# A change to a kernel

A Trainium2 kernel in Tile. Each change is traced through the code before it is run; then its result is given, and at the end why.

## The inputs

From the reference program:

~~~python
D_MODEL = 1024
BATCH = 1
SEQ = 512
DEPTH = 2
DEC_BATCH = 8
DEC_SEQ = 16
PAST_LEN = 128
CHUNK = 64
N_META = 16
D_MIX = D_MODEL
DQK = 64
DVA = 2 * DQK
W_A = D_MIX // 2
H_A = W_A // DVA
C_CONV = D_MIX // 4
CONV_W = 31
DK_C = 64
DV_C = 64
H_C = (D_MIX // 4) // DV_C
D_FF = 2816
FFN_CONV_W = 3
N_BUCKETS = 32
MAX_DIST = 128
Q_BLOCK = 128
REC_BLOCK = 16
EPS = 1e-6
NEG = -1e30
IN_SIZES = (H_A * 2 * DQK, H_A * 2 * DQK, W_A, 2 * C_CONV, H_C * DK_C, H_C * DV_C, H_C * DK_C, H_C * DV_C)
IN_COLS = sum(IN_SIZES)
kernel_name = "hymba_diffattn_conformer_hgrn2_stream"
_drawn_inputs = setup_inputs
def setup_inputs(seed: int = 0) -> dict:
    key = jax.random.key(seed)
    ks = jax.random.split(key, 40)
    def nrm(k, shape, s):
        return jax.random.normal(k, shape, jnp.float32) * s
    return {
        'x_prompt': nrm(ks[0], (BATCH, SEQ, D_MODEL), 1.0),
        'x_sample': nrm(ks[1], (DEC_BATCH, DEC_SEQ, D_MODEL), 1.0),
        'cache_k': nrm(ks[2], (DEPTH, DEC_BATCH, PAST_LEN, H_A, 2, DQK), 1.0),
        'cache_v': nrm(ks[3], (DEPTH, DEC_BATCH, PAST_LEN, H_A, DVA), 1.0),
        'state_conv': nrm(ks[4], (DEPTH, DEC_BATCH, CONV_W - 1, C_CONV), 0.5),
        'state_hgrn': nrm(ks[5], (DEPTH, DEC_BATCH, H_C, DK_C, DV_C), 0.3),
        'state_ffn': nrm(ks[6], (DEPTH, DEC_BATCH, FFN_CONV_W - 1, D_FF), 0.7),
        'meta_tokens': nrm(ks[7], (N_META, D_MODEL), 1.0),
        'rel_bias': nrm(ks[8], (N_BUCKETS, H_A), 0.5),
        'g_mix': 1.0 + nrm(ks[9], (DEPTH, D_MODEL), 0.02),
        'w_in': nrm(ks[10], (DEPTH, D_MODEL, IN_COLS), D_MODEL ** -0.5),
        'g_q': 1.0 + nrm(ks[11], (DEPTH, DQK), 0.02),
        'g_k': 1.0 + nrm(ks[12], (DEPTH, DQK), 0.02),
        'lam_q1': nrm(ks[13], (DEPTH, DQK), 0.1),
        'lam_k1': nrm(ks[14], (DEPTH, DQK), 0.1),
        'lam_q2': nrm(ks[15], (DEPTH, DQK), 0.1),
        'lam_k2': nrm(ks[16], (DEPTH, DQK), 0.1),
        'g_diff': 1.0 + nrm(ks[17], (DEPTH, W_A), 0.02),
        'conv_w': nrm(ks[18], (DEPTH, CONV_W, C_CONV), CONV_W ** -0.5),
        'conv_b': nrm(ks[19], (DEPTH, C_CONV), 0.02),
        'ln_g': 1.0 + nrm(ks[20], (DEPTH, C_CONV), 0.02),
        'ln_b': nrm(ks[21], (DEPTH, C_CONV), 0.02),
        'lb_logits': nrm(ks[22], (DEPTH, H_C * DK_C), 0.5),
        'g_hgrn': 1.0 + nrm(ks[23], (DEPTH, H_C * DV_C), 0.02),
        'w_out': nrm(ks[24], (DEPTH, D_MIX, D_MODEL), D_MIX ** -0.5),
        'g_ffn': 1.0 + nrm(ks[25], (DEPTH, D_MODEL), 0.02),
        'w_up': nrm(ks[26], (DEPTH, D_MODEL, 2 * D_FF), D_MODEL ** -0.5),
        'ffn_conv_w': nrm(ks[27], (DEPTH, FFN_CONV_W, D_FF), FFN_CONV_W ** -0.5),
        'ffn_conv_b': nrm(ks[28], (DEPTH, D_FF), 0.02),
        'w_down': nrm(ks[29], (DEPTH, D_FF, D_MODEL), D_FF ** -0.5),
        'g_final': 1.0 + nrm(ks[30], (D_MODEL,), 0.02),
    }
def setup_inputs(seed=0):
    import zlib
    import numpy as np
    out = dict(_drawn_inputs(seed))
    spreads = {}
    factors = {'g_q': 3.919,
     'g_k': 2.912,
     'g_diff': 4.077,
     'conv_b': 3.295,
     'ln_g': 6.049,
     'ln_b': 6.304,
     'g_hgrn': 7.573,
     'ffn_conv_b': 4.15,
     'g_final': 2.77}
    for name, (base, spread) in spreads.items():
        noise = np.random.default_rng([zlib.crc32(name.encode()), seed]).standard_normal(out[name].shape)
        drawn = base * np.exp(spread * noise) if base else spread * noise
        out[name] = __import__('jax').numpy.asarray(drawn.astype(out[name].dtype))
    for name, factor in factors.items():
        out[name] = (out[name] * factor).astype(out[name].dtype)
    return out
~~~

## The kernel

This version passes the check below. Parts that the changes do not touch are left out, as marked.

~~~python
import math
from contextlib import ExitStack
import numpy as np
import concourse.bass as bass
import concourse.tile as tile
from concourse import mybir
from concourse._compat import with_exitstack
F32 = mybir.dt.float32
F32R = mybir.dt.float32r
I32 = mybir.dt.int32
AF = mybir.ActivationFunctionType
ALU = mybir.AluOpType
AX = mybir.AxisListType
D = 1024
NM = 16
TP = 528
NS = 8
SL = 16
T = 656
HC = 328
PAST = 128
DFF = 2816
NFF = 22
CW = 31
EPS = 1e-6
NEG = -1e30
LS = 656
NSLOT = 53
NPOOL = 8
TPS = 2
NU = 3
FE = 2
FE2 = 2
NR = 3
QES = (0, 0)
NPG = 2
FFN = "V1 G2 V2 S0 G3 D0 V3 G4 V4 G5 V5 S1 G6 D1 V6 G7 V7 G8 V8 G9 V9 S2 G10 V10 S3 D2"
FR = 12
BK = 24
ORDER = "k0 q0 v0 z0 i0 c0 b0 a0 b1 a1 k1 q1 v1 z1 i1 c1 k2 q2 v2 g0 g1 k3 q3 v3"
NW = 4
PARTS = ((0, 6), (6, 6), (12, 6), (18, 4))
CA, CB, CC = ((0, 328), (328, 656)), ((12, 334), (334, 656)), ((16, 336), (336, 656))
NE = 7
LEVELS = (1, 2, 4, 8, 16, 32, 64)
KORD = [4, 5, 6, 7, 0, 1, 2, 3]
COLS, NCOL = {}, 0
for _n, _w in (("id", 128), ("b64", 128), ("g_mix", 16), ("g_ffn", 16), ("g_fin", 8), ("g_hgrn", 4), ("ln_g", 4),
               ("g_q", 2), ("g_k", 2), ("g_diff", 8), ("ln_b", 4), ("conv_b", 4), ("lb", 4), ("ffn_b", 44), ("cvw", 124),
               ("fcw", 132), ("mk", 6 * 64), ("sm", 8), ("sel", 96), ("own", 24), ("cm", 2)):
    COLS[_n] = (NCOL, _w)
    NCOL += _w
NGAIN = 52
def constants():
# ... lines 55 to 68 left out
    n = np.arange(24)
    cst["own"] = (3 * (n // 8) + s3[:, None] == n % 8) & (s3[:, None] < 3)
    cst["cm"] = np.stack([c == 0, c == 1], axis=1)
    rel = np.arange(LS) - 527
# ... lines 73 to 78 left out
def pack(x):
    x = {k: np.asarray(v) for k, v in x.items()}
    cst, onehot = constants()
    def ch(a):
        return a.reshape(-1, 128).T
    small = dict(cst)
    for nm, src in (("g_mix", "g_mix"), ("g_ffn", "g_ffn"), ("g_fin", "g_final"), ("g_hgrn", "g_hgrn"), ("ln_g", "ln_g"),
                    ("g_diff", "g_diff"), ("ln_b", "ln_b"), ("conv_b", "conv_b"), ("lb", "lb_logits"),
                    ("ffn_b", "ffn_conv_b"), ("cvw", "conv_w"), ("fcw", "ffn_conv_w")):
        small[nm] = ch(x[src])
    small["g_q"] = np.concatenate([x["g_q"].T, x["g_q"].T])
    small["g_k"] = np.concatenate([x["g_k"].T, x["g_k"].T])
# ... lines 91 to 99 left out
    def blk(w, order=None):
        l, k, n = w.shape
        w = w.reshape(l, k // 128, 128, n // 128, 128)
        if order is not None:
            w = w[:, order]
        return w.transpose(0, 3, 2, 1, 4).reshape(l, n // 128, 128, k)
# ... lines 106 to 110 left out
OUTS = [("y", (8, 128, T - NM)), ("k", (2, 4, 128, T)), ("v", (2, 4, 128, T)), ("conv", (2, 2, 128, 270)),
        ("hgrn_p", (2, 2, 128, 64)), ("hgrn_s", (2, 2, 128, NS * 64)), ("ffn", (2, 128, NFF * 18))]
def unpack(r):
    y = r["y"].reshape(D, T - NM).T
    k = r["k"].transpose(0, 3, 1, 2).reshape(2, T, 4, 2, 64)
    v = r["v"].transpose(0, 3, 1, 2)
    conv = r["conv"].reshape(2, 256, 9, 30).transpose(0, 2, 3, 1)
    hp = r["hgrn_p"].reshape(2, 1, 4, 64, 64)
    hs = r["hgrn_s"].reshape(2, 4, 64, NS, 64).transpose(0, 3, 1, 2, 4)
    ffn = r["ffn"].reshape(2, 128, NFF, 9, 2).transpose(0, 3, 4, 2, 1).reshape(2, 9, 2, DFF)
    out = (y[:TP - NM].reshape(1, 512, D), y[TP - NM:].reshape(NS, SL, D),
           k[:, :TP].reshape(2, 1, TP, 4, 2, 64), v[:, :TP].reshape(2, 1, TP, 4, 128), conv[:, :1], hp, ffn[:, :1],
           k[:, TP:].reshape(2, NS, SL, 4, 2, 64), v[:, TP:].reshape(2, NS, SL, 4, 128), conv[:, 1:], hs, ffn[:, 1:])
    return tuple(np.ascontiguousarray(a) for a in out)
def dims(ap, *d, off=0):
    return bass.AP(ap.tensor, ap.offset + off, [list(ap.ap[0])] + [list(x) for x in d])
@with_exitstack
def trunk_kernel(ctx: ExitStack, tc: tile.TileContext, i: dict, o: dict, depth: int = 2):
    nc = tc.nc
    ctx.enter_context(nc.allow_non_contiguous_dma(reason="head and state slices"))
    const = ctx.enter_context(tc.tile_pool(name="const", bufs=1))
    wraw = ctx.enter_context(tc.tile_pool(name="wraw", bufs=NR))
    wsp = ctx.enter_context(tc.tile_pool(name="wsp", bufs=NW))
    wcb = ctx.enter_context(tc.tile_pool(name="wcb", bufs=NU))
    slots = ctx.enter_context(tc.tile_pool(name="slots", bufs=NSLOT))
    evs = ctx.enter_context(tc.tile_pool(name="evs", bufs=NE))
    small = ctx.enter_context(tc.tile_pool(name="small", bufs=8))
    psd = ctx.enter_context(tc.tile_pool(name="psd", bufs=3, space=bass.MemoryType.PSUM))
    psb = ctx.enter_context(tc.tile_pool(name="psb", bufs=5, space=bass.MemoryType.PSUM))
    V, A, G, PE = nc.vector, nc.scalar, nc.gpsimd, nc.tensor
    def S(name, dt=F32):
        return slots.tile([128, T], dt, tag="S", name=name)
    def SE(name):
        return evs.tile([128, 674], F32, tag="E", name=name)
    def PB(name):
        return psb.tile([128, 512], F32, tag="b", name=name)
    def PD(name):
        return psd.tile([128, 512], F32, tag="d", name=name)
    QE = [(A.copy, V.tensor_copy, G.tensor_copy)[n] for n in QES]
    HV = [slice(0, HC), slice(HC, T)]
    cst = const.tile([128, NCOL], F32, name="cst")
    xs = [S(f"x{m}") for m in range(8)]
    xdr = tc.dram_tile([8, 128, T], F32, name="x_scr")
    def sm_(name):
        c, w = COLS[name]
        return cst[:, c:c + w]
    ident, b64 = sm_("id"), sm_("b64")
    def mask(n):
        c = COLS["mk"][0] + (n - 1) * 64
        return cst[:, c:c + 64]
    onesd = const.tile([128, 3, 128], F32, name="onesd")
    for n, val in enumerate((1.0 / D, 1.0 / 128, 1.0 / 256)):
        G.memset(onesd[:, n], val)
    epsb = const.tile([128, 1], F32, name="epsb")
    G.memset(epsb, EPS)
    warm = const.tile([128, 1], F32, name="warm")
    A.activation(out=warm, in_=epsb, func=AF.Square)
    g0 = COLS["g_mix"][0]
    gs = cst[:, g0:g0 + NGAIN]
    nc.sync.dma_start(out=gs, in_=i["cst"][:, g0:g0 + NGAIN])
    V.tensor_scalar(out=gs, in0=gs, scalar1=-0.5, scalar2=None, op0=ALU.mult)
    def par(name, k):
        c = COLS[name][0] + k
        return cst[:, c:c + 1]
    cvw = sm_("cvw")
    fcw = sm_("fcw").rearrange("p (l n) -> p l n", l=2)
    neglam = const.tile([128, 2], F32, name="neglam")
    cvec = const.tile([128, 2], F32, name="cvec")
    lb = const.tile([128, 2, 2], F32, name="lb")
    omlb = const.tile([128, 2, 2], F32, name="omlb")
    gdl = const.tile([128, 8], F32, name="gdl")
    BS8 = const.tile([96, 4, 144], F32, name="BS8")
    scr = tc.dram_tile([4, 128, LS], F32, name="bias_scr")
    def setup():
# ... lines 185 to 192 left out
        lsum = const.tile([128, 2, 2], F32, name="lsum")
        V.tensor_reduce(out=lsum, in_=lprod, op=ALU.add, axis=AX.X)
        lexp = const.tile([128, 2, 2], F32, name="lexp")
        A.activation(out=lexp, in_=lsum, func=AF.Exp)
        V.tensor_tensor(out=neglam, in0=lexp[:, 1], in1=lexp[:, 0], op=ALU.subtract)
        for l in range(2):
            V.tensor_scalar(out=neglam[:, l:l + 1], in0=neglam[:, l:l + 1],
# ... lines 200 to 203 left out
        lbe = const.tile([128, 2, 2], F32, name="lbe")
        lbt = const.tile([128, 2], F32, name="lbt")
        lbl = sm_("lb").rearrange("p (l t) -> p l t", l=2)
        V.tensor_tensor(out=lbt, in0=lbl[:, 0], in1=lbl[:, 1], op=ALU.max)
        for l in range(2):
            V.tensor_tensor(out=lbe[:, l], in0=lbl[:, l], in1=lbt, op=ALU.subtract)
        A.activation(out=lbe, in_=lbe, func=AF.Exp)
        V.tensor_tensor(out=lbt, in0=lbe[:, 0], in1=lbe[:, 1], op=ALU.add)
        V.reciprocal(out=lbt, in_=lbt)
        V.memset(lb[:, 0], 0.0)
        V.tensor_tensor(out=lb[:, 1], in0=lbe[:, 1], in1=lbt, op=ALU.mult)
        V.tensor_scalar(out=omlb, in0=lb, scalar1=-1.0, scalar2=1.0, op0=ALU.mult, op1=ALU.add)
        for l in range(2):
            V.tensor_scalar(out=gdl[:, 4 * l:4 * l + 4], in0=sm_("g_diff")[:, 4 * l:4 * l + 4],
                            scalar1=-0.5 * (1.0 - (0.8 - 0.6 * math.exp(-0.3 * l))), scalar2=None, op0=ALU.mult)
        relb = const.tile([32, 4], F32, name="relb")
        nc.sync.dma_start(out=relb, in_=i["rel_bias"])
        oh = S("oh")
        nc.sync.dma_start(out=oh[:32, :LS], in_=i["onehot"])
        rb = S("rb")
        V.tensor_scalar(out=rb[:32, :4], in0=relb, scalar1=8.0, scalar2=None, op0=ALU.mult)
        fs = S("fs")
        for c in range(2):
            ps = PB(f"bps{c}")
            PE.matmul(ps[:4, :HC], lhsT=rb[:32, :4], rhs=oh[:32, HV[c]], start=True, stop=True)
            A.copy(fs[:4, HV[c]], ps[:4, :HC])
        nc.sync.dma_start(out=scr, in_=dims(fs[:4], (0, 128), (1, LS)))
        for s3 in range(3):
            for c in range(2):
                r0 = 32 * s3 + 16 * c
                nc.sync.dma_start(out=BS8[r0:r0 + 16],
                                  in_=bass.AP(scr.tensor, scr.offset + 399, [[LS - 1, 16], [128 * LS, 4], [1, 144]]))
    qx = [const.tile([128, 9, 2, 16], F32, name=f"qx{n}") for n in range(2)]
    for t in qx:
        G.memset(t, 0.0)
    GPW = 2 + TP + NS * 18
    def norm_r(ones, srcs, nm, cc=CA):
        r = S(f"r_{nm}")
        t = S(f"rt_{nm}")
        for c, (a, b) in enumerate(cc):
            ps = PB(f"np_{nm}{c}")
            n = b - a
            for j, s in enumerate(srcs):
                PE.matmul(ps[:, :n], lhsT=ones, rhs=s[:, a:b], start=j == 0, stop=j == len(srcs) - 1)
            A.activation(out=r[:, a:b], in_=ps[:, :n], func=AF.Abs_reciprocal_sqrt, bias=epsb, scale=1.0)
            A.activation(out=t[:, a:b], in_=r[:, a:b], func=AF.Square)
            V.scalar_tensor_tensor(out=t[:, a:b], in0=ps[:, :n], scalar=EPS, in1=t[:, a:b], op0=ALU.add, op1=ALU.mult)
        a, b = cc[0][0], cc[-1][1]
        V.scalar_tensor_tensor(out=r[:, a:b], in0=t[:, a:b], scalar=-3.0, in1=r[:, a:b], op0=ALU.add, op1=ALU.mult)
        return r
    def split(src, g, nm, a=0):
        hi = S(f"hi_{nm}", F32R)
        lo = S(f"lo_{nm}", F32R)
        if g is None:
            A.copy(hi[:, a:T], src[:, a:T])
            V.tensor_tensor(out=lo[:, a:T], in0=src[:, a:T], in1=hi[:, a:T].bitcast(F32), op=ALU.subtract)
        else:
            A.activation(out=hi[:, a:T], in_=src[:, a:T], func=AF.Identity, scale=g)
            V.scalar_tensor_tensor(out=lo[:, a:T], in0=src[:, a:T], scalar=g, in1=hi[:, a:T].bitcast(F32), op0=ALU.mult,
                                   op1=ALU.subtract)
        return hi, lo
    def w_load(w, k0, kt, parts=None):
        raw = wraw.tile([128, 8, 128], F32, tag="raw", name="raw")
        for a, b in parts or ((0, kt),):
            nc.sync.dma_start(out=raw[:, a:b], in_=w[:, (k0 + a) * 128:(k0 + b) * 128].rearrange("p (k n) -> p k n", n=128))
        return raw
    def w_split(raw, kt, a=0):
        half = 4 if kt in (4, 8) else 3
        units = []
        while a < kt:
            n = min(half, kt - a)
            hi = wsp.tile([128, 4, 128], F32R, tag="whi", name="whi")
            lo = wsp.tile([128, 4, 128], F32R, tag="wlo", name="wlo")
            A.copy(hi[:, :n], raw[:, a:a + n])
            V.tensor_tensor(out=lo[:, :n], in0=raw[:, a:a + n], in1=hi[:, :n].bitcast(F32), op=ALU.subtract)
            units += [(hi, lo, m) for m in range(n)]
            a += n
        return units
    def weights(w, k0, kt):
        return w_split(w_load(w, k0, kt), kt)
    def mm3(ps, unit, rr, ab, first, last):
        whi, wlo, n = unit
        hi, lo = rr
        a, b = ab
        for j, (ww, r) in enumerate(((whi, hi), (whi, lo), (wlo, hi))):
            PE.matmul(ps[:, :b - a], lhsT=ww[:, n], rhs=r[:, a:b], start=first and j == 0, stop=last and j == 2)
    def gemm1(units, ks, rhs, nm, ab, P=PD):
        ps = P(f"d_{nm}")
        for k in range(len(ks)):
            mm3(ps, units[k], rhs[ks[k]], ab, k == 0, k == len(ks) - 1)
        return ps
    def gemm(units, ks, rhs, nm, cc=CA, P=PD):
        return [gemm1(units, ks, rhs, f"{c}_{nm}", cc[c], P) for c in range(2)]
    def gemm_group(unit_lists, ks, rhs, nm, cc=CA):
        ps = [[PD(f"e0_{nm}"), PD(f"e1_{nm}")], [PD(f"e2_{nm}"), PB(f"e3_{nm}")], [PB(f"e4_{nm}"), PB(f"e5_{nm}")]]
        last = len(ks) - 1
        for k in range(len(ks)):
            for m, units in enumerate(unit_lists):
                for c in range(2):
                    mm3(ps[m][c], units[k], rhs[ks[k]], cc[c], k == 0, k == last)
        return ps
    def evict_r(ps, r, nm):
        t = SE(nm)
        for c, (a, b) in enumerate(CA):
            V.tensor_tensor(out=t[:, a:b], in0=ps[c][:, :b - a], in1=r[:, a:b], op=ALU.mult)
        return t
    sq_acc = {}
    def sq_add(m, ab=(0, T)):
        a, b = ab
        sq = S(f"sq{m}")
        A.activation(out=sq[:, a:b], in_=xs[m][:, a:b], func=AF.Square)
        if m == 0:
            sq_acc["t"] = sq
        else:
            t = sq_acc["t"]
            (V if m == 7 else G).tensor_tensor(out=t[:, a:b], in0=t[:, a:b], in1=sq[:, a:b], op=ALU.add)
    def add_x(m, ps, cc=CA):
        for c, (a, b) in enumerate(cc):
            V.tensor_tensor(out=xs[m][:, a:b], in0=ps[c][:, :b - a], in1=xs[m][:, a:b], op=ALU.add)
    def x_out(m):
        nc.sync.dma_start(out=xdr[m], in_=xs[m][:, :T])
    def x_in(m, xsrc):
        xs[m] = S(f"x{m}")
        nc.sync.dma_start(out=xs[m][:, :T], in_=xsrc[m])
    def tok_major(src, nm):
        ps = PB(f"tm_{nm}")
        for j in range(4):
            PE.transpose(ps[:, j * 128:(j + 1) * 128], src[:, j * 128:(j + 1) * 128], ident)
        ps2 = PB(f"tm2_{nm}")
        PE.transpose(ps2[:, :128], src[:, 528:656], ident)
        PE.transpose(ps2[:16, 128:256], src[:, 512:528], ident)
        t = S(f"tok_{nm}")
        A.copy(t[:, :512], ps)
        A.copy(t[:, 512:640], ps2[:, :128])
        t2 = small.tile([16, 128], F32, tag="tok2", name="tok2", bufs=2)
        A.copy(t2, ps2[:16, 128:256])
        return t, t2
    def attention(l, h, got, mix):
        def norm_qk(e, nm, gn, sq):
            rr = norm_r(b64, [sq], f"{nm}n{l}{h}")
            V.scalar_tensor_tensor(out=e[:, :T], in0=e[:, :T], scalar=par(gn, l), in1=rr[:, :T], op0=ALU.mult, op1=ALU.mult)
        def square(e, nm):
            sq = S(f"{nm}sq{l}{h}")
            A.activation(out=sq[:, :T], in_=e[:, :T], func=AF.Square)
            return sq
        while ("k", h) not in got:
# ... lines 350 to 369 left out
        P, AT = {}, {}
        def scores(t):
            nk = 144 + 128 * t
            q0 = 16 + 128 * t
            mx = small.tile([128, 4], F32, tag="mx", name="mx")
            sm = small.tile([128, 2], F32, tag="sm", name="sm")
            p = [S(f"p{c}_{l}{h}{t}") for c in range(2)]
            nn = 1 if t < 3 else 2
            w = nk // nn
            ps = PB(f"sc{l}{h}{t}") if t == 0 else None
            for c in range(2):
                for n in range(nn):
                    if t > 0:
                        ps, o0 = PB(f"sc{l}{h}{t}{c}{n}"), 0
                    else:
                        o0 = c * 256
                    PE.matmul(ps[:, o0:o0 + w], lhsT=q[64 * c:64 * c + 64, q0:q0 + 128],
                              rhs=k[64 * c:64 * c + 64, n * w:(n + 1) * w], start=True, stop=True)
                    V.tensor_tensor_reduce(out=p[c][:, n * w:(n + 1) * w], in0=ps[:, o0:o0 + w],
                                           in1=E8[:, TP - nk + n * w:TP - nk + (n + 1) * w], op0=ALU.add, op1=ALU.max,
                                           accum_out=mx[:, n * 2 + c:n * 2 + c + 1], scale=0.125, scalar=-3.0e38)
            if nn == 2:
                V.tensor_tensor(out=mx[:, 0:2], in0=mx[:, 0:2], in1=mx[:, 2:4], op=ALU.max)
            V.tensor_scalar(out=mx[:, 0:2], in0=mx[:, 0:2], scalar1=-1.0, scalar2=None, op0=ALU.mult)
            for c in range(2):
                A.activation(out=p[c][:, :nk], in_=p[c][:, :nk], func=AF.Exp, bias=mx[:, c:c + 1], scale=1.0,
                             accum_out=sm[:, c:c + 1])
            V.reciprocal(out=sm, in_=sm)
# ... lines 398 to 402 left out
        def turn(t):
            nk = 144 + 128 * t
            p = P.pop(t)
            aT = S(f"aT{l}{h}{t}")
            ps = PB(f"aTp{l}{h}{t}")
            for j in range(t + 1):
                PE.transpose(ps[:, j * 128:(j + 1) * 128], p[:, j * 128:(j + 1) * 128], ident)
            ps2 = PB(f"aTq{l}{h}{t}")
            PE.transpose(ps2[:16, :128], p[:, nk - 16:nk], ident)
            A.copy(aT[:, :(t + 1) * 128], ps[:, :(t + 1) * 128])
            A.copy(aT[:16, 512:640], ps2[:16, :128])
            AT[t] = aT
        def pv(t):
            q0 = 16 + 128 * t
            aT = AT.pop(t)
            po = PB(f"po{l}{h}{t}")
            for j in range(t + 1):
                PE.matmul(po[:, :128], lhsT=vt[:, j * 128:(j + 1) * 128], rhs=aT[:, j * 128:(j + 1) * 128], start=j == 0,
                          stop=False)
            if t < 3:
                PE.matmul(po[:, :128], lhsT=vt[:16, (t + 1) * 128:(t + 2) * 128], rhs=aT[:16, 512:640], start=False, stop=True)
            else:
                PE.matmul(po[:, :128], lhsT=vt2, rhs=aT[:16, 512:640], start=False, stop=True)
            A.copy(oh_[:, q0:q0 + 128], po[:, :128])
        x = qx[h % 2]
        kp, vp = [], []
        def past(nm, lst):
            for g in range(2):
                t = S(f"{nm}{l}{h}{g}")
                nc.sync.dma_start(out=t[:, :512], in_=i[nm][l, h, :, g * 512:(g + 1) * 512])
                lst.append(t)
        sv = {}
        def s_scores():
            ps = PB(f"ss{l}{h}")
            for s in range(9):
                g, s3 = s // 3, s % 3
                kk = min(s, 7)
                own = k[:, 528 + 16 * s:544 + 16 * s] if s < 8 else k[:, 0:16]
                out = ps[32 * s3:32 * s3 + 32, g * 144:g * 144 + 144]
                lq = x[:, s].rearrange("p c t -> p (c t)")
                PE.matmul(out[:, :128], lhsT=lq, rhs=kp[kk // 4][:, (kk % 4) * 128:(kk % 4) * 128 + 128], start=True, stop=True)
                PE.matmul(out[:, 128:], lhsT=lq, rhs=own, start=True, stop=True)
            pw = S(f"pw{l}{h}")
            pwv = pw[:96, :432].rearrange("p (g n) -> p g n", g=3)
# ... lines 447 to 449 left out
            mx = small.tile([128, 3], F32, tag="mx3", name="mx3")
            sm = small.tile([128, 3], F32, tag="sm3", name="sm3")
            V.tensor_reduce(out=mx[:96], in_=pwv, op=ALU.max, axis=AX.X)
            V.tensor_scalar(out=mx[:96], in0=mx[:96], scalar1=-0.125, scalar2=None, op0=ALU.mult)
            for g in range(3):
                A.activation(out=pwv[:, g], in_=pwv[:, g], func=AF.Exp, bias=mx[:96, g:g + 1], scale=0.125,
                             accum_out=sm[:96, g:g + 1])
            V.reciprocal(out=sm[:96], in_=sm[:96])
# ... lines 458 to 463 left out
            for g in range(3):
                V.tensor_tensor(out=pov[:, g], in0=dims(pw[:96, g * 144 + 128:], (0, 8), (1, 16)),
                                in1=dims(sm_("own")[:96, 8 * g:], (1, 8), (0, 16)), op=ALU.mult)
            sv.update(pwv=pwv, po=po, selw=selw)
        def s_turn():
            pwv, po, selw = sv["pwv"], sv["po"], sv["selw"]
            ps = PB(f"sa{l}{h}")
            for g in range(3):
                n = 3 if g < 2 else 2
                PE.matmul(ps[:, g * 96:g * 96 + 32 * n], lhsT=pwv[:, g, :128], rhs=selw[:, g, :32 * n], start=True, stop=True)
                PE.matmul(ps[:, 256 + g * 48:256 + g * 48 + 16 * n], lhsT=po[:96, g * 128:(g + 1) * 128],
                          rhs=selw[:, g].rearrange("p (s t) -> p s t", t=32)[:, :n, :16], start=True, stop=True)
            PE.matmul(ps[:16, 384:400], lhsT=pwv[:, 2, 128:144], rhs=selw[:, 2, 64:80], start=True, stop=True)
            a = S(f"sA{l}{h}")
            A.copy(a[:, :384], ps[:, :384])
            A.copy(a[:16, 384:400], ps[:16, 384:400])
            sv["a"] = a
        def s_pv():
            a = sv["a"]
            ps = PB(f"so{l}{h}")
            for s in range(8):
                PE.matmul(ps[32 * (s % 4):32 * (s % 4) + 32, (s // 4) * 128:(s // 4) * 128 + 128], lhsT=a[:, s * 32:(s + 1) * 32],
                          rhs=vp[s // 4][:, (s % 4) * 128:(s % 4) * 128 + 128], start=True, stop=True)
            t = S(f"sot{l}{h}")
            A.copy(t[:, :256], ps[:, :256])
            sv["t"] = t
        def s_out():
            a, t = sv["a"], sv["t"]
            ps = PB(f"sp{l}{h}")
            PE.matmul(ps[:, :128], lhsT=vt[:, 512:640], rhs=a[:, 256:384], start=True, stop=True)
            PE.matmul(ps[:, 128:144], lhsT=vt[:16, 0:128], rhs=a[:16, 384:400], start=True, stop=True)
            for g in range(2):
                PE.transpose(ps[:, 256 + g * 128:384 + g * 128], t[:, g * 128:(g + 1) * 128], ident)
            A.copy(oh_[:, 528:656], ps[:, :128])
            A.copy(oh_[:, 0:16], ps[:, 128:144])
            os_ = oh_[:, 528:656].rearrange("p (s t) -> p s t", s=8)
            V.tensor_tensor(out=os_, in0=ps[:, 256:512].rearrange("p (s t) -> p s t", s=8)[:, :, :16], in1=os_, op=ALU.add)
# ... lines 501 to 531 left out
        V.tensor_tensor(out=oh_[:, :T], in0=oh_[:, :T], in1=rr[:, :T], op=ALU.mult)
        mix[h] = oh_, gdl[:, 4 * l + h:4 * l + h + 1]
    def conv(l, t, got, accs):
        while ("gb", t) not in got or ("ga", t) not in got:
            yield
        ga, gb = got["ga", t], got["gb", t]
        A.activation(out=gb[:, :T], in_=gb[:, :T], func=AF.Sigmoid)
        u = S(f"u{l}{t}")
        ust = S(f"us{l}{t}")[:, :NS * 46].rearrange("p (s n) -> p s n", s=8)
        nc.sync.dma_start(out=ust[:, :, 0:30], in_=i["state_conv"][l, t].rearrange("p (s n) -> p s n", s=8))
        G.memset(u[:, 0:30], 0.0)
        V.tensor_tensor(out=u[:, 30:30 + TP], in0=ga[:, :TP], in1=gb[:, :TP], op=ALU.mult)
        V.tensor_tensor(out=ust[:, :, 30:46], in0=ga[:, TP:T].rearrange("p (s n) -> p s n", s=8),
                        in1=gb[:, TP:T].rearrange("p (s n) -> p s n", s=8), op=ALU.mult)
        cc = S(f"cvc{l}{t}")
        A.copy(cc[:, :30], u[:, TP:TP + 30])
        G.tensor_copy(cc[:, 30:270].rearrange("p (s n) -> p s n", s=8), ust[:, :, 16:46])
        nc.sync.dma_start(out=o["conv"][l, t], in_=cc[:, :270])
        yield
        acc, acc2 = S(f"cva{l}{t}"), S(f"cvb{l}{t}")
        def tap(j):
            wj = cvw[:, l * 62 + j * 2 + t:l * 62 + j * 2 + t + 1]
            return wj, u[:, j:j + TP], ust[:, :, j:j + 16]
        def halves(a):
            return a[:, :TP], a[:, TP:T].rearrange("p (s n) -> p s n", s=8)
        NV = CW - NPOOL
        pool_at = {n * NV // NPOOL: NV + n for n in range(NPOOL)}
        for j in range(NV):
            wj, up, us_ = tap(j)
            ap_, as_ = halves(acc)
            if j == 0:
                cb = par("conv_b", 2 * l + t)
                V.tensor_scalar(out=ap_, in0=up, scalar1=wj, scalar2=cb, op0=ALU.mult, op1=ALU.add)
                V.tensor_scalar(out=as_, in0=us_, scalar1=wj, scalar2=cb, op0=ALU.mult, op1=ALU.add)
            else:
                V.scalar_tensor_tensor(out=ap_, in0=up, scalar=wj, in1=ap_, op0=ALU.mult, op1=ALU.add)
                V.scalar_tensor_tensor(out=as_, in0=us_, scalar=wj, in1=as_, op0=ALU.mult, op1=ALU.add)
            if j in pool_at:
                wj, up, us_ = tap(pool_at[j])
                dst = acc2 if j == 0 else S(f"cvt{l}{j}{t}")
                dp, ds = halves(dst)
                A.activation(out=dp, in_=up, func=AF.Copy, scale=wj)
# ... lines 574 to 578 left out
        V.tensor_tensor(out=acc[:, :T], in0=acc[:, :T], in1=acc2[:, :T], op=ALU.add)
# ... lines 580 to 602 left out
    def hgrn(l, p, got, mix):
# ... lines 604 to 608 left out
        A.activation(out=f[:, :T], in_=z[:, :T], func=AF.Sigmoid)
        A.activation(out=kk[:, :T], in_=z[:, :T], func=AF.Sigmoid, scale=-1.0)
# ... lines 611 to 626 left out
        vm = small.tile([16, 128], F32, tag="vm", name="vm", bufs=2)
# ... lines 628 to 632 left out
        atm = small.tile([16, 2, 16], F32, tag="atm", name="atm", bufs=2)
        def later(x, h):
            return x.rearrange("p (b two t) -> p b two t", two=2, t=h)[:, :, 1]
        def spread(n):
            h = LEVELS[n]
            lo_, n_ = (0, T) if h <= 8 else (16, 512)
            for hh, eng in enumerate(QE):
                pr = slice(64 * hh, 64 * hh + 64)
                eng(qos[n % 2][pr, hh * HC:hh * HC + n_ // 2].rearrange("p (b t) -> p b t", t=h), later(q[pr, lo_:lo_ + n_], h))
        def level(n):
            h = LEVELS[n]
            mk, qo = mask(n).bitcast(I32), qos[n % 2]
            m0 = 8 if h <= 8 else 0
            both = lambda j, n: dims(qo[:, j:], (HC, 2), (1, n))
            ps = PB(f"hl{l}{p}{n}")
            for c in range(4):
                PE.matmul(ps[:, c * 128:(c + 1) * 128], lhsT=kk[:, 16 + 128 * c:144 + 128 * c], rhs=both(m0 + 64 * c, 64),
                          start=True, stop=True)
            if h <= 8:
                ps2 = PB(f"hm{l}{p}{n}")
                PE.matmul(ps2[:, :128], lhsT=kk[:, 528:656], rhs=both(264, 64), start=True, stop=True)
                PE.matmul(ps2[:16, 128:144], lhsT=kk[:, 0:16], rhs=both(0, 8), start=True, stop=True)
            for hh in range(2):
                V.copy_predicated(out=later(att[hh][:, :512], h), mask=dims(mk, (0, 4), (1, 64)),
# ... lines 657 to 661 left out
        V.tensor_tensor(out=prod[:, :T], in0=q[:, :T], in1=kk[:, :T], op=ALU.mult)
        V.tensor_tensor(out=q[:, :T], in0=q[:, :T], in1=f[:, :T], op=ALU.mult)
        even, odd = (lambda a: dims(a, (2, HC))), (lambda a: dims(a, (2, HC), off=1))
        prod2 = S(f"hps{l}{p}")
        V.tensor_tensor(out=prod2[:, :HC], in0=even(kk), in1=odd(q), op=ALU.mult)
        yield
        od = S(f"hod{l}{p}")
        for c in range(2):
            ps = PB(f"hd{l}{p}{c}")
            PE.matmul(ps[:, :HC], lhsT=b64, rhs=prod[:, HV[c]], start=True, stop=True)
            V.scalar_tensor_tensor(out=od[:, HV[c]], in0=ps[:, :HC], scalar=64.0, in1=iv[:, HV[c]], op0=ALU.mult, op1=ALU.mult)
        ps = PB(f"hd{l}{p}2")
        PE.matmul(ps[:, :HC], lhsT=b64, rhs=prod2[:, :HC], start=True, stop=True)
        V.scalar_tensor_tensor(out=prod2[:, :HC], in0=ps[:, :HC], scalar=64.0, in1=even(iv), op0=ALU.mult, op1=ALU.mult)
        V.tensor_tensor(out=odd(od), in0=odd(od), in1=prod2[:, :HC], op=ALU.add)
        totals = {1: f[:, :T]}
        for n, h in enumerate(LEVELS):
# ... lines 679 to 687 left out
            if n > 0:
                level(n)
            lo_, n_ = (0, T) if h <= 8 else (16, 512)
            nb = n_ // (2 * h)
            tv = totals[h].rearrange("p (b two) -> p b two", two=2)
            qv = q[:, lo_:lo_ + n_].rearrange("p (b two t) -> p b two t", b=nb, two=2)
            kv = kk[:, lo_:lo_ + n_].rearrange("p (b two t) -> p b two t", b=nb, two=2)
            nt = S(f"tot{l}{p}{h}") if h <= 2 else small.tile([128, nb], F32, tag=f"tot{nb}", name="tot", bufs=2)
# ... lines 696 to 704 left out
            if h == 8:
                t16 = nt
                totals[16] = nt[:, 1:33]
            else:
                totals[2 * h] = nt[:, :nb]
            if h == 32:
# ... lines 711 to 713 left out
        t128 = totals[128]
        kt = S(f"hkt{l}{p}")
        ps = PB(f"hkp{l}{p}")
        for c in range(4):
# ... lines 718 to 720 left out
        PE.transpose(ps2[:16, 128:256], kk[:, 0:16], ident)
        A.copy(kt[:, :512], ps)
        A.copy(kt[:, 512:640], ps2[:, :128])
        km = small.tile([16, 128], F32, tag="km", name="km", bufs=2)
        A.copy(km, ps2[:16, 128:256])
        otok = small.tile([128, 128], F32, tag="otok", name="otok", bufs=2)
        smask = sm_("sm")
        vxs = []
        for hh in range(2):
            pr = slice(64 * hh, 64 * hh + 64)
            ps = PB(f"hsi{l}{p}{hh}")
            PE.matmul(ps, lhsT=q[pr, 528:656], rhs=s0[pr, :512], start=True, stop=True)
            tmp = S(f"hst{l}{p}{hh}")
            V.tensor_tensor(out=tmp[:, :512].rearrange("p (s v) -> p s v", s=8), in0=ps.rearrange("p (s v) -> p s v", s=8),
# ... lines 735 to 744 left out
        ps0 = PB(f"hs0{l}{p}")
        PE.matmul(ps0[:, :128], lhsT=km, rhs=vm, start=True, stop=True)
        ps = PB(f"hsc{l}{p}")
        for c in range(4):
            cs = slice(c * 128, (c + 1) * 128)
            PE.matmul(ps[:, cs], lhsT=kt[:, cs], rhs=vt[:, cs], start=True, stop=True)
        for hh in range(2):
            pr = slice(64 * hh, 64 * hh + 64)
# ... lines 753 to 762 left out
        for hh in range(2):
            PE.matmul(pst[64 * hh:64 * hh + 64], lhsT=kt[:, 512 + 64 * hh:576 + 64 * hh], rhs=vxs[hh][:, :512], start=True,
                      stop=True)
        s1 = S(f"s1{l}{p}")
        G.tensor_tensor(out=s1[:, :512].rearrange("p (s v) -> p s v", s=8),
                        in0=s0[:, :512].rearrange("p (s v) -> p s v", s=8), in1=dims(t16[:, 33:41], (1, 8), (0, 64)), op=ALU.mult)
        V.tensor_tensor(out=s1[:, :512], in0=s1[:, :512], in1=pst, op=ALU.add)
# ... lines 770 to 772 left out
        for c in range(4):
            cs = slice(c * 128, (c + 1) * 128)
            for hh in range(2):
                pr = slice(64 * hh, 64 * hh + 64)
                PE.matmul(po[pr, cs], lhsT=vt[:, c * 128 + 64 * hh:c * 128 + 64 * hh + 64], rhs=att[hh][:, cs],
                          start=True, stop=False, skip_group_check=True)
            PE.matmul(po[:, cs], lhsT=sall[:, c], rhs=q[:, 16 + 128 * c:144 + 128 * c], start=False, stop=True,
                      skip_group_check=True)
        pq = PB(f"hq{l}{p}")
        for hh in range(2):
            pr = slice(64 * hh, 64 * hh + 64)
            PE.matmul(pq[pr, :128], lhsT=vt[:, 512 + 64 * hh:576 + 64 * hh], rhs=att[hh][:, 512:640], start=True,
                      stop=False, skip_group_check=True)
        PE.matmul(pq[:, :128], lhsT=otok, rhs=ident, start=False, stop=True, skip_group_check=True)
        for hh in range(2):
            pr = slice(64 * hh, 64 * hh + 64)
            PE.matmul(pq[pr, 128:144], lhsT=vm[:, pr], rhs=atm[:, hh], start=True, stop=True, skip_group_check=True)
        oc = S(f"hoc{l}{p}")
        V.tensor_tensor(out=oc[:, 16:528], in0=po, in1=od[:, 16:528], op=ALU.add)
        V.tensor_tensor(out=oc[:, 528:656], in0=pq[:, :128], in1=od[:, 528:656], op=ALU.add)
        V.tensor_tensor(out=oc[:, 0:16], in0=pq[:, 128:144], in1=od[:, 0:16], op=ALU.add)
        sq = S(f"hsq{l}{p}")
        A.activation(out=sq[:, :T], in_=oc[:, :T], func=AF.Square)
        while ("gc", p) not in got:
            yield
        gc = got["gc", p]
        A.activation(out=gc[:, :T], in_=gc[:, :T], func=AF.Silu)
        yield
        rr = norm_r(b64, [sq], f"hn{l}{p}")
        V.tensor_tensor(out=oc[:, :T], in0=oc[:, :T], in1=rr[:, :T], op=ALU.mult)
        V.scalar_tensor_tensor(out=oc[:, :T], in0=oc[:, :T], scalar=par("g_hgrn", 2 * l + p), in1=gc[:, :T], op0=ALU.mult,
                               op1=ALU.mult)
        mix[6 + p] = oc, None
    def ffn_state(l):
        gpast = S(f"gpast{l}")[:, :NFF * 16]
        nc.sync.dma_start(out=gpast, in_=i["state_ffn"][l])
        return gpast.rearrange("p (f n) -> p f n", f=NFF)
    def combos(ra, rb):
        raw = dict(a1=ra[:, :4], a2=ra[:, 4:], b1=rb[:, :4], b2=rb[:, 4:])
        def comb(x, y, op):
            t = wcb.tile([128, 4, 128], F32, tag="wcb", name="wcb")
            G.tensor_tensor(out=t, in0=x, in1=y, op=op)
            return t
        def unit(x):
            hi = wsp.tile([128, 4, 128], F32R, tag="whi", name="whi")
            lo = wsp.tile([128, 4, 128], F32R, tag="wlo", name="wlo")
            A.copy(hi, x)
            V.tensor_tensor(out=lo, in0=x, in1=hi.bitcast(F32), op=ALU.subtract)
            return [(hi, lo, m) for m in range(4)]
        yield unit(raw["a1"])
        yield unit(raw["a2"])
        s1 = comb(raw["b1"], raw["b2"], ALU.add)
        s2 = comb(s1, raw["a1"], ALU.subtract)
        yield unit(s2)
        yield unit(comb(raw["a1"], raw["b1"], ALU.subtract))
        yield unit(raw["b2"])
        yield unit(s1)
        yield unit(comb(raw["a2"], s2, ALU.subtract))
    def strassen(wa, wb, tm, nm, w, dst):
        us = S(f"us_{nm}")
# ... lines 833 to 835 left out
        def put(i, c, ps, u):
            for out, a, b, v in dst(i, c):
                V.tensor_tensor(out=out, in0=v(ps[:, a:b]), in1=v(u[:, a:b]), op=ALU.add)
        units = combos(w_load(wa, 0, 8), w_load(wb, 0, 8))
        def prod(n):
            un = next(units)
            ps = PD(f"d_{nm}{n}")
            for k in range(4):
                mm3(ps, un[k], tm[k][n], (0, w), k == 0, k == 3)
            return ps
        A.copy(u1, prod(0)[:, :w])
        put(0, 0, prod(1), u1)
        ps = prod(2)
        V.tensor_tensor(out=u2, in0=ps[:, :w], in1=u1, op=ALU.add)
        ps = prod(3)
        V.tensor_tensor(out=u3, in0=ps[:, :w], in1=u2, op=ALU.add)
        put(1, 0, prod(4), u3)
        ps = prod(5)
        V.tensor_tensor(out=u4, in0=ps[:, :w], in1=u2, op=ALU.add)
        put(1, 1, ps, u3)
        put(0, 1, prod(6), u4)
    def factors(l, r, cc):
        (a0, a1), (b0, b1) = cc
        w = a1 - a0
        src = []
        for k in range(4):
            for m in (k, k + 4):
# ... lines 863 to 869 left out
            t2, t4 = t[:, :w], t[:, HC:HC + w]
            G.tensor_tensor(out=t1, in0=b12, in1=b11, op=ALU.subtract)
            G.tensor_tensor(out=t2, in0=b22, in1=t1, op=ALU.subtract)
            src.append((b11, b21, t2, t3, t4, t1, b22))
        out = [[] for k in range(4)]
        for n in range(7):
            for k in range(4):
                b11, b21, t2, t3, t4, t1, b22 = src[k]
                if n == 1:
                    G.tensor_tensor(out=t3, in0=b22, in1=xs[k][:, b0:b1], op=ALU.subtract)
                    G.tensor_tensor(out=t4, in0=b21, in1=t2, op=ALU.subtract)
                x = src[k][n]
                t = S(f"fh{l}{k}{n}", F32R)
                hi, lo = t[:, :w], t[:, HC:HC + w]
                A.copy(hi, x)
                V.tensor_tensor(out=lo, in0=x, in1=hi.bitcast(F32), op=ALU.subtract)
                out[k].append((hi, lo))
            yield out
    def by_stream(x):
        return x.rearrange("p (s n) -> p s n", s=8)
    def gate_in(l, ft, gpast, a0):
        g = SE(f"gp{l}{ft}")
        if a0 == 0:
            G.memset(g[:, 0:2], 0.0)
        gs = by_stream(g[:, 2 + TP:])
        G.tensor_copy(gs[:, :, 0:2], by_stream(gpast[:, ft]))
        return g, gs
    def gate_out(l, ft, g, gs, gout, a0):
        G.tensor_copy(gout[:, ft, 0:2], g[:, TP:TP + 2])
        G.tensor_copy(by_stream(gout[:, ft, 2:18]), gs[:, :, 16:18])
        n = GPW - 2
        a = SE(f"ga{l}{ft}")
        fw = lambda j: fcw[:, l, j * NFF + ft:j * NFF + ft + 1]
        A.activation(out=a[:, a0:n], in_=g[:, 2 + a0:2 + n], func=AF.Identity, bias=par("ffn_b", l * NFF + ft), scale=fw(2))
        V.scalar_tensor_tensor(out=a[:, a0:n], in0=g[:, 1 + a0:1 + n], scalar=fw(1), in1=a[:, a0:n], op0=ALU.mult, op1=ALU.add)
        V.scalar_tensor_tensor(out=a[:, a0:n], in0=g[:, a0:n], scalar=fw(0), in1=a[:, a0:n], op0=ALU.mult, op1=ALU.add)
        A.activation(out=a[:, a0:n], in_=a[:, a0:n], func=AF.Gelu_apprx_tanh)
        return a, dims(a[:, TP + 2:], (18, 8), (1, 16))
    same = lambda x: x
    def gate_dst(g, gs, cc):
        (c0, c1), (d0, d1) = cc
        n0 = TP - d0
        return [[(g[:, 2 + c0:2 + c1], 0, c1 - c0, same)],
                [(g[:, 2 + d0:2 + TP], 0, n0, same), (gs[:, :, 2:18], n0, n0 + 128, by_stream)]]
    ks8 = list(range(8))
    for l in range(depth):
        w = i["w_in"][l]
        cols = {"z": 2048, "i": 2304, "qc": 2560, "gc": 2816, "gb": 1792, "ga": 1536, "k": 512, "q": 0, "v": 1024}
        long = {"c": "qc", "g": "gc", "a": "ga", "b": "gb"}
        order = [(long.get(n[0], n[0]), int(n[1])) for n in ORDER.split()]
        col = [cols[a] // 128 + b for a, b in order]
        xsrc = i["x"] if l == 0 else xdr
        got, mix = {}, {}
        hs = []
        if l == 0:
            nc.sync.dma_start(out=xs[0][:, :T], in_=i["x"][0])
            raws = [w_load(w[col[n]], 0, 8, ((0, 4),)) for n in range(3)]
            for m in range(1, 4):
                nc.sync.dma_start(out=xs[m][:, :T], in_=i["x"][m])
            for n in range(3):
                nc.sync.dma_start(out=raws[n][:, 4:], in_=w[col[n], :, 512:].rearrange("p (k n) -> p k n", n=128))
            for m in range(4, 8):
                nc.sync.dma_start(out=xs[m][:, :T], in_=i["x"][m])
            w3 = []
            for m in range(8):
                hs.append(split(xs[m], par("g_mix", m), f"h{l}{m}"))
                if m == 0:
                    w3 = [w_split(raws[n], 4) for n in range(3)]
                if m == 2:
                    w3 = [w3[n] + w_split(raws[n], 8, 4) for n in range(3)]
                sq_add(m)
        else:
            w3 = [weights(w[col[n]], 0, 8) for n in range(3)]
            for m in range(8):
                hs.append(split(xs[m], par("g_mix", 8 * l + m), f"h{l}{m}"))
                x_out(m)
        r = norm_r(onesd[:, 0], [sq_acc["t"]], f"h{l}")
        ps3 = gemm_group(w3, ks8, hs, f"i{l}")
        if l == 0:
            setup()
        nxt = weights(w[col[3]], 0, 8)
        for n in range(3):
            got[order[n]] = evict_r(ps3[n], r, f"e{l}{n}")
        front = [hgrn(l, 0, got, mix), hgrn(l, 1, got, mix)] + [attention(l, h, got, mix) for h in range(4)]
        accs = {}
        back = [conv(l, 0, got, accs), conv(l, 1, got, accs), conv_norm(l, accs, mix)]
        def advance(gens):
            for g in list(gens):
                try:
                    next(g)
                except StopIteration:
                    gens.remove(g)
        gpast = None
        for n in range(3, 24):
            advance(front)
            ps = gemm(nxt, ks8, hs, f"i{l}{n}")
            got[order[n]] = evict_r(ps, r, f"e{l}{n}")
            if n < 23:
                nxt = weights(w[col[n + 1]], 0, 8)
            advance(back)
            if n >= FR:
                advance(front)
            if n >= BK:
                advance(back)
        wo = i["w_out"][l]
        cx, cy = (CB, CC) if l == depth - 1 else (CA, CA)
        ka, kb = KORD[:6], KORD[6:]
        while any(k not in mix for k in ka):
            advance(front)
            advance(back)
        nxt = weights(wo[0], 0, 6)
        for k in ka:
            mix[k] = split(*mix[k], f"mx{l}{k}")
        for m in range(8):
            advance(front)
            x_in(m, xsrc)
            ps = gemm(nxt, ka, mix, f"oa{l}{m}", cx)
            add_x(m, ps, cx)
            nxt = weights(wo[m + 1], 0, 6) if m < 7 else weights(wo[0], 6, 2)
            advance(front)
        while front:
# ... lines 991 to 996 left out
        for m in range(8):
# ... lines 998 to 1002 left out
            if m < 7:
                nxt = weights(wo[m + 1], 6, 2)
        r = norm_r(onesd[:, 0], [sq_acc["t"]], f"h2{l}", cx)
        w3 = [weights(wu[n], 0, 8) for n in (0, 1, NFF)]
        ps3 = gemm_group(w3, ks8, hs, f"u{l}", cx)
        gout = S(f"gout{l}")[:, :NFF * 18].rearrange("p (f n) -> p f n", f=NFF)
        wd = i["w_down"][l]
# ... lines 1010 to 1014 left out
        def plain_gate(ft, ps):
            g, gs_ = gate_in(l, ft, gpast, a0)
            for c, dd in enumerate(gate_dst(g, gs_, cx)):
                for out, a, b, v in dd:
                    V.tensor_tensor(out=out, in0=v(ps[c][:, a:b]), in1=v(r[:, cx[c][0] + a:cx[c][0] + b]), op=ALU.mult)
            gates[ft] = gate_out(l, ft, g, gs_, gout, a0)
# ... lines 1021 to 1024 left out
        for ft in range(2):
            ps = ps3[2] if ft == 0 else gemm(weights(wu[NFF + 1], 0, 8), ks8, hs, f"v{l}1", cx, PB)
            a, av = gates.pop(ft)
            G.tensor_tensor(out=a[:, a0:TP], in0=a[:, a0:TP], in1=r[:, a0:TP], op=ALU.mult)
# ... lines 1029 to 1035 left out
        for ft in range(2, 2 + NPG):
            plain_gate(ft, gemm(weights(wu[ft], 0, 8), ks8, hs, f"g{l}{ft}", cx))
        for tm in fac:
            pass
        def up_gate(p):
            fts = (2 * p, 2 * p + 1)
            gg = [gate_in(l, ft, gpast, a0) for ft in fts]
            strassen(wu[fts[0]], wu[fts[1]], tm, f"g{l}{p}", cw, lambda n, c: gate_dst(*gg[n], cx)[c])
            for ft, (g, gs_) in zip(fts, gg):
                gates[ft] = gate_out(l, ft, g, gs_, gout, a0)
        def up_val(p):
            fts = (2 * p, 2 * p + 1)
            vv = [S(f"gv{l}{ft}") for ft in fts]
            strassen(wu[NFF + fts[0]], wu[NFF + fts[1]], tm, f"v{l}{p}", cw,
                     lambda n, c: [(vv[n][:, cx[c][0]:cx[c][1]], 0, cw, same)])
            for ft, v in zip(fts, vv):
                a, av = gates.pop(ft)
                G.tensor_tensor(out=v[:, a0:TP], in0=v[:, a0:TP], in1=a[:, a0:TP], op=ALU.mult)
                vs_ = by_stream(v[:, TP:T])
                G.tensor_tensor(out=vs_, in0=vs_, in1=av, op=ALU.mult)
                vals[ft] = v
        def val_split(n):
            f0, nf = PARTS[n]
            for ft in range(f0, f0 + nf):
                gts[ft] = split(vals.pop(ft), None, f"g{l}{ft}", a0)
        def down(n, last=False):
            f0, nf = PARTS[n]
            ks = list(range(f0, f0 + nf))
            for m in range(8):
                if n == 0:
                    x_in(m, xdr)
                add_x(m, gemm(weights(wd[m], f0, nf), ks, gts, f"dn{l}{n}{m}", cy), cy)
                if last:
                    sq_add(m)
# ... lines 1070 to 1073 left out
        if l < depth - 1:
            down(3, True)
    f0, nf = PARTS[3]
    ks = list(range(f0, f0 + nf))
    ys = [SE(f"y{m}") for m in range(8)]
    for c, ab in enumerate(CC):
        a, b = ab
        for m in range(8):
            ps = gemm1(weights(wd[m], f0, nf), ks, gts, f"fin{c}{m}", ab)
            V.tensor_tensor(out=xs[m][:, a:b], in0=ps[:, :b - a], in1=xs[m][:, a:b], op=ALU.add)
            sq_add(m, ab)
            A.activation(out=ys[m][:, a:b], in_=xs[m][:, a:b], func=AF.Copy, scale=par("g_fin", m))
        r = norm_r(onesd[:, 0], [sq_acc["t"]], f"fin{c}", (ab,))
        for m in range(8):
            (G if m in (2, 5, 7) else V).tensor_tensor(out=ys[m][:, a:b], in0=ys[m][:, a:b], in1=r[:, a:b], op=ALU.mult)
            (nc.scalar if m % 2 else nc.sync).dma_start(out=o["y"][m, :, a - NM:b - NM], in_=ys[m][:, a:b])
def kernel(**inputs):
    import concourse.bacc as _bacc
    from concourse.bass_utils import run_bass_kernel_spmd as _run
    nc = _bacc.Bacc("TRN2", target_bir_lowering=False, num_devices=1)
    arrays, ins, outs = {}, {}, {}
    for name, a in pack(inputs).items():
        arrays[f"in_{name}"] = a
        ins[name] = nc.dram_tensor(f"in_{name}", a.shape, mybir.dt.from_np(a.dtype), kind="ExternalInput").ap()
    for name, shape in OUTS:
        outs[name] = nc.dram_tensor(f"out_{name}", shape, F32, kind="ExternalOutput").ap()
    with tile.TileContext(nc) as tc:
        trunk_kernel(tc, ins, outs)
    r = _run(nc, [arrays], core_ids=[0])
    return unpack({name: r.results[0][f"out_{name}"] for name, _ in OUTS})
~~~

## The check

Each version is built for the chip and then run in the instruction-level simulator with its race detector on. The run must end, and the outputs must be finite and agree with the reference within bounds. A version can fail by a data race, a semaphore race, a deadlock, NaN or inf, wrong values, a read of memory that it has not written, or a refusal by the build. The simulator fills memory that was never written with NaN and refuses most reads of bytes that still belong to an earlier tile. Tile gives a tile its slot at its first write; tiles of one tag take their slots in the order in which the code first writes them, while other ready work may be reordered; a deadlock over slots is found when the kernel is built. The race detector takes semaphore waits and drains, with what follows from them, as order. Queue order serves between TensorE's matmuls and transposes, except in the row-tile case below; on another engine it does not order a compute instruction's write after an earlier compute instruction's read, whatever the distance. It also counts as data races, when nothing orders them, two engines on one PSUM bank and 32-partition quadrant, reads included; two matmuls from different row tiles of one tiling mode into one bank and quadrant; and two Pool instructions in which different Q7 cores both read or both write the same 16 partitions, the cores being counted from each operand's start partition. A wait on an engine's compute instruction covers its earlier compute instructions. Most reads of SBUF or PSUM bytes last written under another tensor's name are refused, padding included.

## Change 1, to the kernel above

~~~diff
--- before.py
+++ after.py
@@ -251,6 +251,10 @@
         a, b = cc[0][0], cc[-1][1]
         V.scalar_tensor_tensor(out=r[:, a:b], in0=t[:, a:b], scalar=-3.0, in1=r[:, a:b], op0=ALU.add, op1=ALU.mult)
         return r
+    start = {"on": False}
+    def seq(ins):
+        if start["on"]:
+            tc.keep_in_program_order(ins)
     def split(src, g, nm, a=0):
         hi = S(f"hi_{nm}", F32R)
         lo = S(f"lo_{nm}", F32R)
@@ -258,9 +262,9 @@
             A.copy(hi[:, a:T], src[:, a:T])
             V.tensor_tensor(out=lo[:, a:T], in0=src[:, a:T], in1=hi[:, a:T].bitcast(F32), op=ALU.subtract)
         else:
-            A.activation(out=hi[:, a:T], in_=src[:, a:T], func=AF.Identity, scale=g)
-            V.scalar_tensor_tensor(out=lo[:, a:T], in0=src[:, a:T], scalar=g, in1=hi[:, a:T].bitcast(F32), op0=ALU.mult,
-                                   op1=ALU.subtract)
+            seq(A.activation(out=hi[:, a:T], in_=src[:, a:T], func=AF.Identity, scale=g))
+            seq(V.scalar_tensor_tensor(out=lo[:, a:T], in0=src[:, a:T], scalar=g, in1=hi[:, a:T].bitcast(F32), op0=ALU.mult,
+                                       op1=ALU.subtract))
         return hi, lo
     def w_load(w, k0, kt, parts=None):
         raw = wraw.tile([128, 8, 128], F32, tag="raw", name="raw")
@@ -274,8 +278,8 @@
             n = min(half, kt - a)
             hi = wsp.tile([128, 4, 128], F32R, tag="whi", name="whi")
             lo = wsp.tile([128, 4, 128], F32R, tag="wlo", name="wlo")
-            A.copy(hi[:, :n], raw[:, a:a + n])
-            V.tensor_tensor(out=lo[:, :n], in0=raw[:, a:a + n], in1=hi[:, :n].bitcast(F32), op=ALU.subtract)
+            seq(A.copy(hi[:, :n], raw[:, a:a + n]))
+            seq(V.tensor_tensor(out=lo[:, :n], in0=raw[:, a:a + n], in1=hi[:, :n].bitcast(F32), op=ALU.subtract))
             units += [(hi, lo, m) for m in range(n)]
             a += n
         return units
@@ -931,12 +935,15 @@
             for m in range(4, 8):
                 nc.sync.dma_start(out=xs[m][:, :T], in_=i["x"][m])
             w3 = []
+            start["on"] = True
             for m in range(8):
                 hs.append(split(xs[m], par("g_mix", m), f"h{l}{m}"))
                 if m == 0:
                     w3 = [w_split(raws[n], 4) for n in range(3)]
-                if m == 2:
+                if m == 3:
                     w3 = [w3[n] + w_split(raws[n], 8, 4) for n in range(3)]
+            start["on"] = False
+            for m in range(8):
                 sq_add(m)
         else:
             w3 = [weights(w[col[n]], 0, 8) for n in range(3)]
~~~

### Trace

1. The hunks, in order.
- Hunk 1 adds the dict `start` and the helper `seq`, which calls `tc.keep_in_program_order(ins)` while `start["on"]` is true. No tile is touched.
- Hunk 2 wraps the scaled branch of `split` in `seq`: the ScalarE write of `hi` and the VectorE write of `lo`, both tag "S".
- Hunk 3 wraps the two instructions of `w_split` in `seq`: tags "whi" and "wlo" of pool `wsp`, reading tag "raw".
- Hunk 4 turns `seq` on for the layer 0 split loop, moves the second `w_split` from `m == 2` to `m == 3`, and moves `sq_add(m)` into its own loop after it. It touches "S", "whi", "wlo", "raw" and `sq_acc`.

2. The helper. Every call passes the return value of an engine builder. The Trainium skill does not say what `keep_in_program_order` does, and its body is not printed. By its name it holds the marked instructions in the order written. The trace takes that reading, per engine, and also tests a single order across both engines. `start["on"]` is false for layer 1 and for all later `weights` calls, so only this loop is pinned.

3. Slots of `wsp`. The pool has `bufs=NW`, and `NW = 4`, so "whi" and "wlo" have four slots each. `w_split(raws[n], 4)` has `half = 4` and makes one pair for k 0 to 3. `w_split(raws[n], 8, 4)` starts at `a=4` and makes one pair for k 4 to 7. Name the first three pairs A0, A1, A2 and the second three B0, B1, B2. Six pairs meet four slots: A0, A1, A2, B0 take free slots. B1 and B2 each need a released slot, and only the A pairs can give one, since B0 is read up to k = 7.

4. When an A pair is released. `gemm_group` loops `for k`, then `for m, units`, then `for c`. The last reads of A0 are the `mm3` calls at k = 3, m = 0, with `rhs[ks[3]] = hs[3]`, both `hi` and `lo`. A1 is last read at k = 3, m = 1. So B1 and B2 cannot be written before `hi_h03` and `lo_h03` exist.

5. The pinned ScalarE order after the change: hi0, whiA0, whiA1, whiA2, hi1, hi2, hi3, whiB0, whiB1, whiB2, hi4, hi5, hi6, hi7. VectorE has the same order with lo and wlo. Does whiB1 stand ahead of something that its slot needs? It needs the matmuls of k 0 to 3 for m = 0. These read hs[0..3] and the A pairs, all earlier in both lists. At `m == 2` whiB1 would have stood before hi3 and closed a cycle under pinning. The line `if m == 3:` places it behind `split(xs[3], ...)`, so the cycle does not form.

6. The matmuls need PSUM tiles: `PD` e0, e1, e2 in `psd` with `bufs=3`, and `PB` e3, e4, e5 in `psb` with `bufs=5`. At k = 0 all six groups open. Before them in the code, `norm_r(onesd[:, 0], [sq_acc["t"]], ...)` creates `np_h00` and `np_h01`, also tag "b". Tiles of one tag are first written in code order, so e3 is first written after both np tiles. The np matmuls read `sq_acc["t"]`, which is complete only after `sq_add(7)`.

7. This gives a new chain to test. A1 is read by the groups e2 and e3, and A2 by e4 and e5. Their release therefore needs e3 written, which needs np_h00 and np_h01 written, which needs all eight squares and their adds. A0 is read only by e0 and e1, tag "d", so B1 gets A0's slot without the norm. B2 needs the slot of A1 or A2, so whiB2 waits on the np matmuls, and these wait on `sq7`.

8. Can the squares run while whiB2 waits? asks about the squares: `sq_add` calls are not pinned, since they do not go through `seq`. But `sq = S(f"sq{m}")` has tag "S", the tag of `hi` and `lo` in `split`. In the new code order the "S" tiles are first written as x0..x7, hi0, lo0, ..., hi7, lo7, then sq0..sq7. So sq0 is first written after lo7 and hi7.

9. Closing the chain. hi4 is pinned behind whiB2 on ScalarE by `seq(A.activation(out=hi[:, a:T], ...))` and `seq(A.copy(hi[:, :n], raw[:, a:a + n]))`. The links:
- whiB2 waits for a "whi" slot. The holders are A1, A2, B0 and B1 (in A0's slot).
- A1 waits for e3's matmuls at k 0 to 3. A2 waits for e4 and e5. B0 and B1 wait for k = 4 to 7, which read hs[4..7].
- e3, e4, e5 come after np_h00 and np_h01 in the first-write order of tag "b".
- The np matmuls read `sq_acc["t"]`, built from sq0 to sq7.
- sq0 comes after hi4 to lo7 in the first-write order of tag "S".
- hi4 comes after whiB2 by the pin.
No holder can release. Step 5 cleared B1 only; B2 is caught in a cycle. The same ring holds on VectorE for wloB2 and lo4.

10. Why the earlier version escapes. There sq7 also followed hi7 in tag "S", but nothing forced hi3..hi7 behind whiB2. ScalarE could write them and the squares while whiB2 waited, then the norm and e3 followed, and A1 was released. The pin removes that freedom. A single order across both engines only adds edges, so the cycle stands under either reading of step 2.

11. The remaining places. The reads of `raw[:, 4:8]` follow `dma_start(out=raws[n][:, 4:], ...)`, written earlier under the same tile. `wraw` has `NR = 3` slots for the three raws. `sq_add(0)` still sets `sq_acc["t"]` first and `norm_r` still reads it after `sq_add(7)`; the sum order is unchanged. Live "S" tiles reach 8 + 16 + 8 + 2 = 34 of 53. No operand, engine or dtype changes. `setup` is called after `gemm_group`, so its `PB` and "S" tiles come later in tag order and do not enter the ring.

12. Weighing. No race, unwritten read or value change appears. The ring of step 9 rests on printed lines and the first-write order of a tag, and holds on every schedule, provided the helper orders the marked instructions as its name says. That is the one uncertain link: a softer helper would leave the old freedom and the version would pass. A deadlock over slots is found when the kernel is built, so the forecast is a deadlock at build, with whiB2 waiting for a `wsp` slot.

Verdict before the run: it deadlocks (chance of passing: 17 in 100).

### Result

The version deadlocked.

~~~text
DeadlockException: Deadlock detected!
Tile atm_9886 (needed by I-10102, InstMemset from kernel.py::691) is waiting for a slot of tag 'atm' (without tag= or offset=, a tile's tag is its name) of pool 'small' (bufs=2); all of that tag's slots are held by atm_2155, atm_726.
Tile whi_168 (needed by I-170, InstTensorCopy from kernel.py::281) is waiting for a slot of tag 'whi' (without tag= or offset=, a tile's tag is its name) of pool 'wsp' (bufs=4); all of that tag's slots are held by whi_140, whi_144, whi_160, whi_164.
Tile raw_582 (needed by I-583, InstDMACopy from kernel.py::272) is waiting for a slot of tag 'raw' (without tag= or offset=, a tile's tag is its name) of pool 'wraw' (bufs=3); all of that tag's slots are held by raw_120, raw_423, raw_500.
If the tiles on a line above must be live at the same time, raise bufs= for their tag or give some of them another tag.
  line 1107, in kernel: with tile.TileContext(nc) as tc:
~~~

## Trying a fix

Step 9 found this ring. `whi_168` is B2; its `wsp` holders `whi_140`, `whi_144`, `whi_160`, `whi_164` are A1, A2, B0, B1, with A0 already released. B2's split must leave the pinned stretch before `hi4`; more slots would cost SBUF.

~~~diff
--- before.py
+++ after.py
@@ -942,8 +942,9 @@
                     w3 = [w_split(raws[n], 4) for n in range(3)]
                 if m == 3:
-                    w3 = [w3[n] + w_split(raws[n], 8, 4) for n in range(3)]
+                    w3 = [w3[n] + (w_split(raws[n], 8, 4) if n < 2 else []) for n in range(3)]
             start["on"] = False
             for m in range(8):
                 sq_add(m)
+            w3[2] = w3[2] + w_split(raws[2], 8, 4)
         else:
             w3 = [weights(w[col[n]], 0, 8) for n in range(3)]
~~~

Only B0 and B1 now stand before `hi4`, and B1 takes the slot of A0, which needs no norm. Then `hi4` to `hi7`, the squares, the norm and e3 to e5 can follow, A1 is released and B2 gets its slot. B2 needs no pin. Tile counts and values stay the same. The remaining risk is a second ring later in the kernel or an unexpected effect of the helper. Chance of passing: 85 in 100.

The patched version passed the check.

The build no longer deadlocks and the check passes; the version was not run on a chip. The patch cures the fault and gives up the third second-half split's pinned place before `hi4`; both edits ran only together. "B2's split must leave the pinned stretch before `hi4`" is too strong: by step 11 tag "S" has 53 − 34 = 19 spare slots, so by that count second halves kept there could have stayed pinned.

## Why change 1 failed

The rule is Tile's: a tile gets its slot at its first write, and tiles of one tag are first written in code order. Code order alone does not bind ready work of different tags, so before the change ScalarE could write the remaining `hi` tiles while a "whi" write waited. `seq` took that freedom away, and the waits cannot be met.

On a chip. The build stops while the instructions are being ordered, so no program exists and nothing reaches a chip.

The trace in hindsight. Steps 7, 8 and 9 decided the case, and they hold. The counts of six pairs on four slots and 34 of 53 recount correctly. Steps 2 and 12 rested on a reading of the name `keep_in_program_order`, whose body is not printed; the deadlock, and the pass of the patched version once one split was unpinned, bear out that the pin is binding here. Step 5's cycle at `m == 2` was not run. Step 9's VectorE ring for "wlo" is not named in the message, likely because that write first reads the waiting `hi`; the patched version moves both writes of that split out of the pinned stretch.

To carry over. When a change pins instructions in program order and a tag has more tiles in use than `bufs`, follow each waiting tile's release through every reader of the slot holders, including the first-write order of the PSUM and SBUF tags those readers use. For at least one of the slot holders, no link may need an instruction pinned behind the waiting write.
